# A change to a kernel

A Trainium2 kernel in raw Bass. Each change is traced through the code before it is run; then its result is given, and at the end why.

## The inputs

From the reference program:

~~~python
D_MODEL = 2048
BATCH = 1
SEQ = 512
DEPTH = 1
DEC_BATCH = 8
DEC_SEQ = 4
PAST_LEN = 4096
PAGE_SIZE = 128
HEAD_DIM = 128
N_META = 16
H_ATT = D_MODEL // 256
H_CONV = D_MODEL // 512
H_MLSTM = D_MODEL // 512
D_ATT = H_ATT * HEAD_DIM
D_CONV = H_CONV * HEAD_DIM
D_MLSTM = H_MLSTM * HEAD_DIM
D_MIX = D_ATT + D_CONV + D_MLSTM
CONV_WIDTH = 3
D_FF = 4 * D_MODEL
Q_BLOCK = 128
CHUNK = 128
D_IN = 3 * D_ATT + 3 * D_CONV + 4 * D_MLSTM + 2 * H_MLSTM
ALPHA = (2 * DEPTH) ** 0.25
BETA_INIT = (8 * DEPTH) ** -0.25
SB_SCALE = HEAD_DIM ** -0.5
SB_BIAS_INIT = -6.0
MLSTM_K_SCALE = HEAD_DIM ** -0.5
LN_EPS = 1e-5
RMS_EPS = 1e-6
kernel_name = 'hymba_sb_conv_mlstm_step'
_drawn_inputs = setup_inputs
def setup_inputs(seed: int = 0) -> dict:
    key = jax.random.key(seed)
    ks = jax.random.split(key, 23)
    f32 = jnp.float32
    n_pages = PAST_LEN // PAGE_SIZE
    n_phys = (DEC_BATCH * n_pages * 5) // 4
    def nrm(k, shape, scale=1.0):
        return jax.random.normal(k, shape, f32) * scale
    page_table = jax.random.permutation(ks[4], n_phys)[: DEC_BATCH * n_pages]
    page_table = page_table.reshape(DEC_BATCH, n_pages).astype(jnp.int32)
    return {
        'x_prompt': nrm(ks[0], (BATCH, SEQ, D_MODEL)),
        'x_sample': nrm(ks[1], (DEC_BATCH, DEC_SEQ, D_MODEL)),
        'cache_k': nrm(ks[2], (DEPTH, n_phys, PAGE_SIZE, H_ATT, HEAD_DIM)),
        'cache_v': nrm(ks[3], (DEPTH, n_phys, PAGE_SIZE, H_ATT, HEAD_DIM)),
        'page_table': page_table,
        'state_conv': nrm(ks[5], (DEPTH, DEC_BATCH, CONV_WIDTH - 1, D_CONV)),
        'state_C': nrm(ks[6], (DEPTH, DEC_BATCH, H_MLSTM, HEAD_DIM, HEAD_DIM), 0.1),
        'state_n': nrm(ks[7], (DEPTH, DEC_BATCH, H_MLSTM, HEAD_DIM), 0.1),
        'state_m': nrm(ks[8], (DEPTH, DEC_BATCH, H_MLSTM)),
        'meta_tokens': nrm(ks[9], (N_META, D_MODEL)),
        'w_in': nrm(ks[10], (DEPTH, D_MODEL, D_IN), D_MODEL ** -0.5),
        'sb_bias': SB_BIAS_INIT + nrm(ks[22], (DEPTH, H_ATT), 0.1),
        'conv_w': nrm(ks[11], (DEPTH, CONV_WIDTH, D_CONV), CONV_WIDTH ** -0.5),
        'b_i': nrm(ks[12], (DEPTH, H_MLSTM), 0.1),
        'b_f': 3.0 + nrm(ks[13], (DEPTH, H_MLSTM), 0.5),
        'g_mix': 1.0 + nrm(ks[14], (DEPTH, D_MIX), 0.05),
        'w_out': nrm(ks[15], (DEPTH, D_MIX, D_MODEL), BETA_INIT * D_MIX ** -0.5),
        'ln1_g': 1.0 + nrm(ks[16], (DEPTH, D_MODEL), 0.05),
        'ln1_b': nrm(ks[17], (DEPTH, D_MODEL), 0.02),
        'w_up': nrm(ks[18], (DEPTH, D_MODEL, D_FF), D_MODEL ** -0.5),
        'w_down': nrm(ks[19], (DEPTH, D_FF, D_MODEL), BETA_INIT * D_FF ** -0.5),
        'ln2_g': 1.0 + nrm(ks[20], (DEPTH, D_MODEL), 0.05),
        'ln2_b': nrm(ks[21], (DEPTH, D_MODEL), 0.02),
    }
def setup_inputs(seed=0):
    import zlib
    import numpy as np
    out = dict(_drawn_inputs(seed))
    spreads = {}
    factors = {'ln1_b': 2.687, 'ln2_b': 2.772}
    for name, (base, spread) in spreads.items():
        noise = np.random.default_rng([zlib.crc32(name.encode()), seed]).standard_normal(out[name].shape)
        drawn = base * np.exp(spread * noise) if base else spread * noise
        out[name] = __import__('jax').numpy.asarray(drawn.astype(out[name].dtype))
    for name, factor in factors.items():
        out[name] = (out[name] * factor).astype(out[name].dtype)
    return out
~~~

## The kernel

This version passes the check below. Parts that the changes do not touch are left out, as marked.

~~~python
import math
from contextlib import ExitStack
import concourse.bass as bass
from concourse import mybir
F32 = mybir.dt.float32
F32R = mybir.dt.float32r
I32 = mybir.dt.int32
ALU = mybir.AluOpType
ACT = mybir.ActivationFunctionType
P = 128
D = 2048
KT = D // P
KH = KT // 2
NMETA, SEQ = 16, 512
TP = NMETA + SEQ
NB, NQ = 8, 4
NS = NB * NQ
T = TP + NS
HALF = T // 2
NTT = 5
TAIL = T - 4 * P
TM = T - NMETA
HALF_M = TM // 2
TT = [(t * P, P if t < 4 else TAIL) for t in range(NTT)]
TTM = [(t * P, P if t < 4 else NS) for t in range(NTT)]
HA, HC, HM = 8, 4, 4
HD = 128
NPAGE, PAGE = 32, 128
# ... lines 29 to 35 left out
U_MQ, U_MK, U_MV, U_MO = (3 * HA + 3 * HC + i * HM for i in range(4))
U_GATE = U_MO + HM
COL_GATE = U_GATE * HD
class Chain:
    def __init__(self, eng, sem, base=0):
        self.eng, self.sem, self.base, self.n = eng, sem, base, 0
    def __call__(self, ins):
        self.n += 1
        ins.then_inc(self.sem, 1)
        self.eng.wait_ge(self.sem, self.base + self.n)
# ... lines 46 to 49 left out
def two(ap):
    return ap.rearrange("p (a b) -> p a b", a=2)
def page_of(eng, dram, pages, n):
    return bass.ds(eng.value_load(pages[0:1, bass.ds(n, 1)], min_val=0, max_val=dram["cache_k"].shape[1] - 1), 1)
# ... lines 54 to 58 left out
    return bass.AP(column.tensor, column.offset, [column.ap[0], [0, n]])
NSTEP = 8
NR = PAGE // 32
NJ = HA // 2
ROW = HA * HD
# ... lines 64 to 86 stand in the diff
def value_slot(m):
    return m % VR if m < LAST else (VR, VR + 1, 1, 2, 0)[(m - LAST) % (VR + EXTRA)]
def value_before(m):
    return next((n for n in range(m - 1, -1, -1) if value_slot(n) == value_slot(m)), None)
def value_fill(m):
    return 1 + sum(value_slot(n) == value_slot(m) for n in range(m))
def value_issue(m):
    n = value_before(m)
    return TAIL_SLOT - 2 if m in (LAST, LAST + 1) else (-1 if n is None else n // 2) + LAG
def without_meta(u):
    return u < U_K or U_BC <= u < U_CC or U_MQ <= u < U_MK or U_MO <= u < U_GATE
def half_columns(u, half):
# ... lines 99 to 106 stand in the diff
    keep["prj_sems"] = []
    RAW, WH, STAGE = 3, 3, 3
    XT = 4 * NTT
    with ExitStack() as ctx:
        def sb(name, shape, dt=F32):
            return ctx.enter_context(nc.sbuf_tensor("prj_" + name, shape, dt))
        def sem(name):
            keep["prj_sems"].append(nc.alloc_semaphore("prj_" + name))
            return keep["prj_sems"][-1]
        def ps(name, shape):
            return ctx.enter_context(nc.psum_tensor("prj_" + name, shape, F32))
        xh, xl = sb("xh", [P, KT, T], F32R), sb("xl", [P, KT, T], F32R)
        raw = [sb(f"raw{i}", [P, CK, 2 * P]) for i in range(RAW)]
        wh = [sb(f"wh{i}", [P, CK, 2 * P], F32R) for i in range(WH)]
        wl = [sb(f"wl{i}", [P, CK, 2 * P], F32R) for i in range(WH)]
        stage = [sb(f"stage{i}", [P, T]) for i in range(STAGE)]
# ... lines 123 to 127 left out
        fade, drop, enter = ig, lf, x1[:, 0:NS]
        small = spare[0:HM, 7 * T:7 * T + 96]
        cols = keep["cols"]
        b_col, e_col = (cols[:, i * NTT * HM:(i + 1) * NTT * HM].rearrange("p (t m) -> p t m", t=NTT) for i in range(2))
# ... lines 132 to 139 left out
        aT = base[:, 2 * NR * ROW:2 * NR * ROW + 1024].rearrange("p (s j w c) -> p s j w c", s=NSTEP, j=NJ, w=4)
# ... lines 141 to 143 left out
        page_of_row, lane, key_rows = (sb(x, [P, NB * NSTEP], I32) for x in ("page_of_row", "lane", "key_rows"))
        x_nat = [k_nat[t // 2][:, 2 * (t % 2):2 * (t % 2) + 2, :] for t in range(4)] + [v_nat[:, 0:2, :]]
        x_nat = [x.rearrange("p a n -> p (a n)") for x in x_nat]
        G = ps("G", [P, 4, 512])
        S = ps("S", [P, 2, 512])
        O, X = ps("O", [P, 512]), ps("X", [P, 512])
        BANKS = [G[:, i, :] for i in range(4)] + [S[:, 0, :], S[:, 1, :], O[:, :], X[:, :]]
        x_in = [sem(f"x_in{i}") for i in range(NTT)]
        raw_full = [sem(f"raw_full{i}") for i in range(RAW)]
        stored = [sem(f"stored{i}") for i in range(STAGE)]
        k_in = [sem(f"k_in{i}") for i in range(2)]
        v_in = [sem(f"v_in{i}") for i in range(VR)]
        (x_ps, xh_done, xl_done, scratch_out, hi_done, lo_done, unit0_done, chunk_done, evac_done, consts, small_in, pages_in,
         table_in, kt_done, q_done, qk_done, p_done, dve, a_done, aT_ps, aT_done, av_done, o_copied, oT_ps,
         o_taken, gate_in, gate_dve, gate_act, gate_ps, gate_out, att_in) = (sem(x) for x in (
             "x_ps xh_done xl_done scratch_out hi_done lo_done unit0_done chunk_done evac_done consts small_in pages_in "
             "table_in kt_done q_done qk_done p_done dve a_done aT_ps aT_done av_done o_copied oT_ps "
             "o_taken gate_in gate_dve gate_act gate_ps gate_out att_in").split())
        v_in += [sem(f"v_last{i}") for i in range(EXTRA)]
# ... lines 163 to 174 stand in the diff
                eng.wait_ge(lo_done, n - RAW + 1)
            if gate_chunk(n):
                k0 = 8 * (n - QCHUNK)
                src = w_in[:, k0:k0 + 8, COL_GATE + 8 - P:COL_GATE + 8]
# ... lines 179 to 185 stand in the diff
        def _(sp):
            meta, xp = dram["meta_tokens"], dram["x_prompt"][0]
            xs = dram["x_sample"].rearrange("b q d -> (b q) d")
            load_w(sp, 0)
            for t, (t0, r) in enumerate(TT):
                if t == 0:
                    sp.dma_start(x_nat[0][0:NMETA, :], meta).then_inc(x_in[0], 16)
                    sp.dma_start(x_nat[0][NMETA:P, :], xp[0:P - NMETA, :]).then_inc(x_in[0], 16)
                elif t < 4:
                    sp.dma_start(x_nat[t], xp[t0 - NMETA:t0 - NMETA + P, :]).then_inc(x_in[t], 16)
                else:
                    sp.dma_start(x_nat[4][0:NMETA, :], xp[SEQ - NMETA:SEQ, :]).then_inc(x_in[4], 16)
                    sp.dma_start(x_nat[4][NMETA:TAIL, :], xs).then_inc(x_in[4], 16)
            def load_v(m):
                if value_before(m) is not None:
                    sp.wait_ge(av_done, value_before(m) + 1)
                elif m >= LAST:
                    sp.wait_ge(kt_done, NB * NSTEP - 1)
                step, half = divmod(m, 2)
                b, s = divmod(step, NSTEP)
                for q in range(2):
                    src = dram["cache_v"][0][page_of(sp, dram, pages, b * NPAGE + 8 * (2 * half + q) + s)].rearrange("a t h d -> (a t) (h d)")
                    sp.dma_start(value(m, q), src).then_inc(v_in[value_slot(m)], 16)
            def load_gates():
                sp.wait_ge(qk_done, NB * NSTEP)
                is_stored(sp, U_GATE)
                gates = dram["prj_scratch"][U_GATE]
# ... lines 213 to 218 left out
            def load_heads():
                sp.wait_ge(kt_done, NB * NSTEP)
                sp.dma_start(bias8, every_partition(dram["sb_bias"], HA)).then_inc(att_in, 16)
                for h in range(2):
                    for j, u in enumerate((U_Q, U_K, U_V)):
                        is_stored(sp, u + h)
                        sp.dma_start(keep["heads"][h][j], dram["prj_scratch"][u + h]).then_inc(att_in, 16)
            for n in range(1, RAW):
                load_w(sp, n)
            sp.dma_start(pages[:, :], dram["page_table"].rearrange("(a b) n -> a (b n)", a=1)).then_inc(pages_in, 16)
# ... lines 229 to 235 stand in the diff
                if k == -QCHUNK:
                    sp.wait_ge(pages_in, 16)
# ... lines 238 to 245 stand in the diff
                    if value_issue(m) == k:
                        load_v(m)
                if k == TAIL_SLOT + 2:
                    load_heads()
# ... lines 250 to 253 left out
                sp.dma_start(dram["m_sample"][0].rearrange("b m -> m b"), small[:, 80:80 + NB]).then_inc(gate_out, 16)
            sp.wait_ge(gate_act, 3)
            sp.dma_start(dram["gate_scratch"][:, T:T + NS], enter).then_inc(gate_out, 16)
            sp.wait_ge(gate_out, 64)
# ... lines 258 to 264 stand in the diff
            G_.memset(ident[:, :], 0.0).then_inc(consts, 1)
            po.wait_ge(consts, 1)
            G_.affine_select(out=ident[:, :], in_=ident[:, :], compare_op=ALU.not_equal, fill=1.0, base=0,
                             pattern=[[-1, P]], channel_multiplier=1).then_inc(consts, 1)
# ... lines 269 to 274 left out
            for quarter in range(4):
                ins = G_.iota(lane[32 * quarter:32 * (quarter + 1), :], pattern=[[0, NB * NSTEP]], base=0, channel_multiplier=1)
# ... lines 277 to 283 left out
            with nc.allow_non_contiguous_dma("128 words"):
                bias = dram["sb_bias"]
                for j in range(NJ):
                    for w in range(4):
                        for g in range(2):
                            row = 32 * j + 8 * w + NQ * g
# ... lines 290 to 292 left out
            for n in range(NB * NSTEP):
                if n < 2:
                    po.wait_ge(chunk_done, 4 + 5 * n)
# ... lines 296 to 300 left out
            po.wait_ge(kt_done, NB * NSTEP)
# ... lines 302 to 312 left out
            G_.memset(mask_tail[0:NMETA, 512:TP], 1.0).then_inc(consts, 1)
# ... lines 314 to 316 left out
            G_.affine_select(out=mask_tail[:, 0:512], in_=mask_tail[:, 0:512], compare_op=ALU.is_ge, fill=0.0,
                             base=NMETA - 1, pattern=[[0, 512]], channel_multiplier=-1)
# ... lines 319 to 321 left out
        def _(pe):
            mm, tr = nc.tensor.matmul, nc.tensor.transpose
            pe.wait_ge(consts, 2)
            for t, (t0, r) in enumerate(TT):
                pe.wait_ge(x_in[t], 32 if t in (0, 4) else 16)
                for g in range(4):
# ... lines 328 to 330 left out
                        pe.wait_ge(xl_done, n - 7)
                    for k in range(4):
                        last = tr(BANKS[n % 8][:, k * r:(k + 1) * r], x_nat[t][0:r, (4 * g + k) * P:(4 * g + k + 1) * P],
                                  ident[0:r, 0:r])
# ... lines 335 to 365 stand in the diff
            def scores(k):
                b, s = divmod(k, NSTEP)
                pe.wait_ge(kt_done, k + 1)
                if s == 0:
# ... lines 370 to 378 left out
            def weigh(k):
                b, s = divmod(k, NSTEP)
# ... lines 381 to 383 left out
                for half in range(2):
                    m = 2 * k + half
                    pe.wait_ge(v_in[value_slot(m)], 32 * value_fill(m))
                    for q in range(2):
                        quarter = 2 * half + q
                        for j in range(NJ):
                            last = mm(O[32 * j:32 * j + 2 * NQ, 0:2 * HD], aT[:, s, j, quarter, :],
                                      value(m, q)[:, 2 * HD * j:2 * HD * (j + 1)],
                                      start=(s == 0 and quarter == 0), stop=(s == NSTEP - 1 and quarter == 3))
                    last.then_inc(av_done, 1)
            def turn(b, half):
                pe.wait_ge(a_done, b + 1)
                if b + half > 0:
                    pe.wait_ge(aT_done, 2 * b + half)
                if b > 1 and half == 0:
                    pe.wait_ge(o_taken, b - 1)
                for s in range(4):
                    last = tr(X[:, s * P:(s + 1) * P], prob[:, (4 * half + s) * P:(4 * half + s + 1) * P], ident[:, :])
                last.then_inc(aT_ps, 1)
# ... lines 403 to 408 left out
            def turn_gates():
                pe.wait_ge(p_done, 2 * NB)
                pe.wait_ge(gate_dve, 2)
                pe.wait_ge(gate_act, 3)
                for n, row in enumerate((gap, drop)):
                    for t, (t0, r) in enumerate(TT):
                        tr(S[0:r, 0, 64 * n + HM * t:64 * n + HM * (t + 1)], row[:, t0:t0 + r], ident[0:HM, 0:HM])
# ... lines 416 to 431 stand in the diff
                    turn_gates()
            turn_output(NB - 1)
        @block.scalar
        def _(ac):
            A = nc.scalar.activation
            def high(n):
                ac.wait_ge(raw_full[n % RAW], 16 * (n // RAW + 1))
                if n >= WH:
                    ac.wait_ge(chunk_done, n - WH + 1)
# ... lines 441 to 443 left out
            for x in stage:
                A(x[:, 0:NMETA], ident[:, 0:NMETA], ACT.Copy, scale=0.0)
            for n in range(XT):
                t, g = divmod(n, 4)
                t0, r = TT[t]
# ... lines 449 to 476 stand in the diff
                    ac.wait_ge(evac_done, HA)
                else:
                    ac.wait_ge(qk_done, NSTEP * b)
                for quarter in range(4):
                    for db in range(4):
                        out = qd[32 * quarter:32 * (quarter + 1), :, 0, db, 8 * quarter:8 * quarter + NQ]
                        row, j = out.ap[0], out.ap[1]
                        out = bass.AP(out.tensor, out.offset, [row, j, [4 * 32 + NQ, 2], [1, NQ]])
                        ins = A(out, qs[32 * db:32 * (db + 1), :, NQ * b:NQ * (b + 1)].rearrange("p (j g) q -> p j g q", g=2), ACT.Copy)
                ins.then_inc(q_done, 1)
            def probabilities(b, half):
                ac.wait_ge(qk_done, NSTEP * b + 4 * half + 4)
                if b == 0 and half == 0:
                    ac.wait_ge(small_in, 16 * 8 * NJ)
                if b > 0 and half == 0:
                    ac.wait_ge(aT_ps, 2 * b)
                A(prob[:, 512 * half:512 * (half + 1)].rearrange("p (s i r) -> p s r i", s=4, r=NR),
                  S[:, half, :].rearrange("p (s r i) -> p s r i", s=4, r=NR), ACT.Sigmoid, bias=brow[:, 0:1], scale=SCALE).then_inc(p_done, 1)
            def weights(b, half):
                ac.wait_ge(aT_ps, 2 * b + half + 1)
                if b > 0 and half == 0:
                    ac.wait_ge(av_done, 2 * NSTEP * b)
                A(aT[:, 4 * half:4 * half + 4, :, :, :].rearrange("p s j w c -> p (s j w c)"), X[:, :], ACT.Copy).then_inc(aT_done, 1)
            def output(b):
                ac.wait_ge(av_done, 2 * NSTEP * (b + 1))
                if b > 0:
                    ac.wait_ge(oT_ps, b)
                A(o_sb[:, :], O[:, 0:2 * HD], ACT.Copy).then_inc(o_copied, 1)
            loaded = RAW
            for k in range(-QCHUNK, NSLOT):
                b, s = divmod(k, NSTEP)
                late, turning = divmod(k - LAG, NSTEP)
                if s == 0 and 1 <= b <= NB:
# ... lines 510 to 532 stand in the diff
                if k == TAIL_SLOT + 3:
                    ac.wait_ge(gate_dve, 1)
                    A(lf, cf, ACT.Exp).then_inc(gate_act, 1)
                    ac.wait_ge(gate_act, 1)
                    A(x1, lf, ACT.Ln, bias=1.0).then_inc(gate_act, 1)
                if k == TAIL_SLOT + 4:
                    ac.wait_ge(gate_dve, 2)
                    A(drop, m_run, ACT.Exp, scale=-1.0)
                    A(enter, f[:, 0:NS], ACT.Exp)
                    A(small[:, 64:64 + NB], f[:, NQ - 1:NS:NQ], ACT.Exp).then_inc(gate_act, 1)
            output(NB - 1)
        @block.vector
        def _(dv):
# ... lines 546 to 569 left out
            def kept(b, half):
                dv.wait_ge(p_done, 2 * b + half + 1)
# ... lines 572 to 583 left out
            def take_output(b):
                dv.wait_ge(oT_ps, b + 1)
                for g in range(2):
                    src = X[:, g * HD:(g + 1) * HD].rearrange("p (j c) -> p j c", j=NJ)[:, :, NQ * g:NQ * (g + 1)]
# ... lines 588 to 625 left out
            for k in range(-QCHUNK, NSLOT):
                b, s = divmod(k, NSTEP)
                late, turning = divmod(k - LAG, NSTEP)
# ... lines 629 to 645 left out
def phase_mix(nc, dram, keep, rest):
# ... lines 647 to 649 left out
    with ExitStack() as ctx:
        def sb(name, shape, dt=F32):
            return ctx.enter_context(nc.sbuf_tensor("mix_" + name, shape, dt))
        def sem(name):
            return ctx.enter_context(nc.semaphore("mix_" + name))
        def ps(name, shape):
            return ctx.enter_context(nc.psum_tensor("mix_" + name, shape, F32))
# ... lines 657 to 671 left out
        cols = sb("cols", [P, 2 * NTT * HM + HM + HA])
# ... lines 673 to 690 left out
        first = [sum(wide[0:k]) for k in range(NTT)]
# ... lines 692 to 707 left out
        G = [ps(f"G{i}", [P, 2, 512]) for i in range(2)]
        B4, B5, B6, B7 = (ps(f"B{i}", [P, 512]) for i in range(4, 8))
        S45 = [B4, B5]
        AT = [G[0][:, i, :] for i in range(2)]
# ... lines 712 to 730 left out
        SPREAD = (G[1][:, 0, :], G[1][:, 1, :], B5, B6)
# ... lines 732 to 740 left out
        def _(sp):
# ... lines 742 to 771 left out
            for m in range(HM):
                sp.dma_start(m_row[:, m, :], every_partition(rows[m, 0:T], T)).then_inc(rows_in, 16)
                sp.dma_start(sbc[:, m, :], every_partition(rows[m, T:T + NS], NS)).then_inc(rows_in, 16)
            for u in range(2):
                sp.dma_start(w_raw[:, u, :, :], dram["w_out"][0][:, u * P:(u + 1) * P].rearrange("(k p) n -> p k n", p=P))\
                    .then_inc(w_in, 16)
# ... lines 778 to 783 left out
            sp.wait_ge(w_in, 32)
        @block.tensor
        def _(pe):
# ... lines 787 to 818 left out
            def turn(i):
                h, n = divmod(i, NTT)
                t = ORDER[n]
                r = TT[t][1]
                pe.wait_ge(a_done, i + 1)
                if i >= 2:
                    pe.wait_ge(aT_done, i - 1)
                if n == 0:
                    pe.wait_ge(kv_act, h + 1)
                    mm(B6[:, 320:320 + NS], along_row(tn[0:TAIL, h:h + 1], P), ident[0:TAIL, NMETA:TAIL], start=True, stop=True)
                for k in range(t + 1):
                    kr = TT[k][1]
                    last = tr(AT[i % 2][0:kr, k * r:(k + 1) * r], attn[i % 3][0:r, k * P:k * P + kr], ident[0:r, 0:r])
                last.then_inc(aT_ps, 1)
# ... lines 833 to 872 left out
            def similar(m, k):
                q_T, k_T, v_T, o_T = mls[m % 2]
                k0, kr = TT[k]
# ... lines 876 to 878 left out
                end = T if k == 4 else TP
# ... lines 880 to 885 left out
            def gather(m):
# ... lines 887 to 890 left out
                for t, (t0, r) in enumerate(TT):
                    if t < 4:
                        for k in range(t + 1):
                            k0 = TT[k][0]
                            mm(N[t], ws[k][:, t0 - k0:t0 - k0 + P], v[:, k, :], start=(k == 0), stop=(k == t))
                    else:
                        mm(N[4][0:TAIL, :], ws[4][0:TAIL, :], v[0:TAIL, 4, :], start=True, stop=False)
                        for k in range(4):
                            k0 = TT[k][0]
# ... lines 900 to 971 left out
            for h in range(KT):
                if h >= len(SPREAD):
                    pe.wait_ge(norm_done, h - len(SPREAD) + 1)
                out, row = SPREAD[h % len(SPREAD)][:, 0:HALF_M], root_row(h)
                mm(out, along_row(ident_r[:, row:row + 1], P), rs_hi[:, :], start=True, stop=False)
                mm(out, along_row(ident_r[:, row:row + 1], P), rs_lo[:, :], start=False, stop=True).then_inc(bc_ps, 1)
# ... lines 978 to 980 left out
        def _(ac):
            A = nc.scalar.activation
            step = Chain(ac, act)
            def sigmoid(i):
# ... lines 985 to 999 left out
                else:
                    bank = S45[(t + 1) % 2]
# ... lines 1002 to 1005 left out
            def copy_aT(i):
# ... lines 1007 to 1009 left out
                bank = AT[i % 2]
                ac.wait_ge(aT_ps, i + 1)
                if t == 4:
# ... lines 1013 to 1015 left out
                    A(attnT4[0:r, 4, :], bank[0:r, 4 * r:5 * r], ACT.Copy).then_inc(aT_done, 1)
# ... lines 1017 to 1043 left out
            def square(h):
                if h >= len(sq):
                    ac.wait_ge(sq_ps, 1)
                A(sq[h % len(sq)], hT[:, h, NMETA:T], ACT.Square).then_inc(sq_done, 1)
# ... lines 1048 to 1053 left out
            for m in range(HM):
# ... lines 1055 to 1070 left out
                if m == 2:
                    ac.wait_ge(w_in, 32)
# ... lines 1073 to 1096 left out
                for b in range(NB):
                    col = NMETA + NQ * b + NQ - 1
# ... lines 1099 to 1118 left out
            for c in range(2):
                A(sd[c], G[1][:, c, 0:HALF_M], ACT.Sqrt, scale=1.0 / HD, bias=eps[:, 0:1]).then_inc(sd_done, 1)
# ... lines 1121 to 1125 left out
        def _(dv):
            V = nc.vector
            step = Chain(dv, dve)
            step(V.tensor_copy(cols[:, :], keep["cols"]))
# ... lines 1130 to 1153 left out
            for i in range(ITEMS + 4):
# ... lines 1155 to 1161 left out
                if n == 3 and h < HA:
# ... lines 1163 to 1165 left out
                    V.tensor_tensor(hT[:, h, TP:T], own[:, :], B6[:, 256 + NMETA:256 + TAIL], ALU.add).then_inc(tail_done, 1)
# ... lines 1167 to 1187 left out
            def arguments(m, places):
                for n in places:
                    k = ML_ORDER[n]
                    k0, kr = TT[k]
                    end = T if k == 4 else TP
                    V.tensor_scalar(w[m % 2][k][0:kr, :], m_row[0:kr, m, k0:end], b_col[0:kr, k, m:m + 1], 0.0, ALU.add, ALU.min)\
                        .then_inc(e_arg, 1)
            def weights(m, n):
                k = ML_ORDER[n]
                k0, kr = TT[k]
                wk, out = w[m % 2][k], ws[k]
                dv.wait_ge(e_done, NTT * m + n + 1)
                if k == 4:
                    step(V.tensor_tensor(wk[0:kr, :], wk[0:kr, :], mask_tail_le[:, :], ALU.mult))
                else:
                    step(V.tensor_tensor(wk[:, 0:P], wk[:, 0:P], mask_le[:, :], ALU.mult))
                dv.wait_ge(sml_ps, 4 * m + max(n, 1))
                if k == 0:
                    V.tensor_tensor(out[:, 0:512], wk[:, 0:512], SCORE[0], ALU.mult)
                    ins = V.tensor_tensor(out[:, 512:TP], wk[:, 512:TP], B5[:, 0:NMETA], ALU.mult)
                else:
                    ins = V.tensor_tensor(out[0:kr, :], wk[0:kr, :], SCORE[k][0:kr, :], ALU.mult)
                ins.then_inc(w_done, 1)
# ... lines 1211 to 1288 left out
        def _(po):
# ... lines 1290 to 1314 left out
            for h in range(HA):
                po.wait_ge(kv_act, h + 1)
                for n, name in ((1, "k"), (0, "v")):
                    prompt, sample = dram[name + "_prompt"][0, 0], dram[name + "_sample"][0]
                    src = kvn[h % 2]
                    po.dma_start(prompt[0:512, h, :].rearrange("(t p) d -> p t d", p=P), src[:, n, 0:4, :]).then_inc(kv_out[h % 2], 16)
                    po.dma_start(prompt[512:TP, h, :], src[0:NMETA, n, 4, :]).then_inc(kv_out[h % 2], 16)
                    po.dma_start(sample[:, :, h, :].rearrange("b q d -> (b q) d"), src[NMETA:TAIL, n, 4, :]).then_inc(kv_out[h % 2], 16)
# ... lines 1323 to 1345 left out
NPASS = 2 * KT
# ... lines 1347 to 1352 left out
def phase_out(nc, dram, keep, big):
# ... lines 1354 to 1356 left out
    with ExitStack() as ctx:
# ... lines 1358 to 1370 left out
        def sem(name):
            return ctx.enter_context(nc.semaphore("out_" + name))
# ... lines 1373 to 1381 left out
        G = big["G"]
        R, SQ = G[3], G[2]
        SPREAD = [x[:, i, 0:HALF_M] for x in (R, SQ) for i in range(2)]
# ... lines 1385 to 1395 left out
        def _(sp):
            w_out = dram["w_out"][0].rearrange("(k p) n -> p k n", p=P)
            w_up = dram["w_up"][0].rearrange("(k p) n -> p k n", p=P)
            def load_w(n):
                src, u = (w_out, n % KT) if n < NPASS else (w_up, n - NPASS)
                for i, ks in enumerate(HALF_K):
                    sp.wait_ge(lo_done, 2 * (n - 2) + i + 1)
                    sp.dma_start(raw[n % 2][:, ks, :], src[:, ks, u * P:(u + 1) * P]).then_inc(raw_full[n % 2], 16)
            def load_x(j):
# ... lines 1405 to 1407 left out
                at = NMETA + c * HALF_M
# ... lines 1409 to 1439 left out
        def _(pe):
# ... lines 1441 to 1455 left out
            def spread(h):
                if h >= len(SPREAD):
                    pe.wait_ge(norm_done, h - len(SPREAD) + 1)
                row = along_row(ident_r[:, root_row(h):root_row(h) + 1], P)
                mm(SPREAD[h % len(SPREAD)], row, root_hi[:, :], start=True, stop=False)
                mm(SPREAD[h % len(SPREAD)], row, root_lo[:, :], start=False, stop=True).then_inc(bc_ps, 1)
# ... lines 1462 to 1697 left out
CH = 6
NBLK = DFF // (2 * P)
NUP = NBLK - 2
NCHK = NUP // CH
NPAIR = KT // 2
def phase_ff(nc, dram, keep, big):
    xh, xl, raw, ring_h, ring_l, y, G = (big[x] for x in ("xh", "xl", "raw", "ring_h", "ring_l", "y", "G"))
# ... lines 1705 to 1717 left out
    with ExitStack() as ctx:
        def sem(name):
            return ctx.enter_context(nc.semaphore("ff_" + name))
        u2 = keep["small"][:, 0:FB * TM].rearrange("p (a n) -> p a n", a=FB)
        HI, LO = xh + big["th"], xl + big["tl"]
# ... lines 1723 to 1727 left out
        def over(name, shape, at, dt=F32):
# ... lines 1729 to 1735 left out
        SUMS = ("T1", "T3", "T2", "T4")
        COMBOS = 7
# ... lines 1738 to 1755 left out
        X = [[G[2 * i + d // 2][:, d % 2, :] for d in range(DOWN)] for i in range(2)]
# ... lines 1757 to 1779 left out
        def part(slot, kp):
# ... lines 1781 to 1803 left out
        def weights_in(g, role):
            if g < NUP:
                return raw_full[role], 16 * (g + 2)
            place, times = five_at(g, role)
# ... lines 1808 to 1814 left out
        def block_u(b, k, c):
            at = 4 + 2 * (1 - k) + c
# ... lines 1817 to 1821 left out
        def sum_of(b, name):
            at = SUMS.index(name)
# ... lines 1824 to 1832 left out
        def _(sp):
# ... lines 1834 to 1842 left out
            def load_role(g, role):
# ... lines 1844 to 1847 left out
                k0, cols = 1 + CH * chunk, slice((2 * p + role // 2) * P, (2 * p + role // 2 + 1) * P)
                landed, to = five_full[five_at(g, role)[0]], weights_of(g, role)
                if in_halves(g, role):
                    for i in range(2):
                        sp.dma_start(to[:, :, P * i:P * (i + 1)], w_pairs[:, role % 2, k0 + i:k0 + CH:2, cols]).then_inc(landed, 16)
                else:
                    sp.dma_start(to.rearrange("p a (b n) -> p (a b) n", n=P), w_pairs[:, role % 2, k0:k0 + CH, cols]).then_inc(landed, 16)
# ... lines 1855 to 1861 left out
            def fill_window(chunk, n, j):
                at = 2 * COMBOS * chunk + 2 * n + j
# ... lines 1864 to 1967 left out
            for d in range(DOWN):
                sp.dma_start(ys[:, QUARTERS[d]], out_s[NS * d:NS * (d + 1), :]).then_inc(stored, 16)
            for t in range(NT - 1):
                sp.wait_ge(end_dve, DVE_AT[f"out {t}"])
                sp.dma_start(yp[tokens(t), :], out[t]).then_inc(stored, 16)
            for d in range(DOWN):
                sp.wait_ge(end_dve, DVE_AT[f"out 3.{d}"])
                sp.dma_start(yp[tokens(3), QUARTERS[d]], out[3][:, QUARTERS[d]]).then_inc(stored, 16)
            for q in range(4):
                sp.wait_ge(raw_full[q], 16 * NBLK)
            sp.wait_ge(stored, 16 * (DOWN + NT - 1 + DOWN))
        @block.tensor
        def _(pe):
# ... lines 1981 to 2012 left out
            def seven(g):
                banks, wide = banks_of(g), g < NUP
                v = g - NUP
                for n, (role, x) in enumerate(PRODUCTS):
# ... lines 2017 to 2031 left out
                    if wide:
                        hi, lo, nk = HI[x], LO[x], KH
                    else:
# ... lines 2035 to 2037 left out
                        at = 2 * COMBOS * chunk + 2 * n
                        hi, lo = (window[:, (at + j) % NSLOTS, :, :] for j in range(2))
                        nk = CH
# ... lines 2041 to 2060 left out
            def down_last(base):
# ... lines 2062 to 2064 left out
                for t in range(NT):
                    if t >= 2:
                        pe.wait_ge(end_dve, DVE_AT[f"centre {t - 2}"])
                    for d in range(DOWN):
# ... lines 2069 to 2073 left out
                        bank = X[t % 2][d]
# ... lines 2075 to 2095 left out
        def _(ac):
            A = nc.scalar.activation
            def high(n, src, wide=True):
# ... lines 2099 to 2104 left out
                A(ring(ring_h, n, wide), src, ACT.Copy).then_inc(hi_done, 1)
            def take(m, out):
                A(two(out), G[m][:, :, 0:HALF_M], ACT.Copy).then_inc(copied, 1)
# ... lines 2108 to 2140 left out
            def copy(out, bank, g, n):
                ac.wait_ge(up_done, product_at(g, n))
                A(out, bank, ACT.Copy).then_inc(copied, 1)
# ... lines 2144 to 2165 left out
            for g in range(NUP):
                b, banks = block_of(g), banks_of(g)
# ... lines 2168 to 2217 left out
        def _(dv):
            V = nc.vector
            def low(n, src, wide=True):
                dv.wait_ge(hi_done, n + 1)
                V.tensor_tensor(ring(ring_l, n, wide), src, ring(ring_h, n, wide).bitcast(F32), ALU.subtract).then_inc(lo_done, 1)
            def relu_square(x):
                V.scalar_tensor_tensor(x, x, 0.0, x, ALU.max, ALU.mult).then_inc(relu_done, 1)
            def add_first(t):
                dv.wait_ge(down_ps, t + 1)
                out = two(y[:, first_tile(t), :])
                V.scalar_tensor_tensor(out, G[2 + t % 2][:, :, 0:HALF_M], 1.0 / ALPHA, out, ALU.mult, ALU.add).then_inc(y_done, 1)
# ... lines 2229 to 2316 left out
            for g in range(NUP):
                b, banks = block_of(g), banks_of(g)
# ... lines 2319 to 2340 left out
            def to_y(out, src):
                V.scalar_tensor_tensor(out, src, 1.0 / ALPHA, out, ALU.mult, ALU.add).then_inc(y_done, 1)
# ... lines 2343 to 2347 left out
            for v in range(NVISIT):
                g = NUP + v
                p, banks = v % NPAIR, banks_of(g)
# ... lines 2351 to 2444 left out
            for d, cols in enumerate(QUARTERS):
                if d == 3:
                    root(3)
                V.scalar_tensor_tensor(out[3][:, cols], X[1][d], mv[:, 4:5], gain[:, cols], ALU.subtract, ALU.mult).then_inc(end_dve, 1)
# ... lines 2449 to 2475 left out
def phase_mlp(nc, dram, keep):
    with ExitStack() as ctx:
# ... lines 2478 to 2485 left out
            tiles = [nc.alloc_sbuf_tensor_at(f"big_x{n}{i}", [P, KH, HALF_M], F32R, offset=big["at"] + (at + j) * COMBO)[:, :, :]
                     for i, at in enumerate(COMBO_AT)]
            big["x" + n], big["t" + n] = tiles[0:4], tiles[4:7]
        big["G"] = [ctx.enter_context(nc.psum_tensor(f"big_G{i}", [P, 2, 512], F32)) for i in range(4)]
# ... lines 2490 to 2499 left out
def program(nc, dram):
    with ExitStack() as ctx:
        def sb(name, shape, dt=F32):
            return ctx.enter_context(nc.sbuf_tensor(name, shape, dt))
# ... lines 2504 to 2528 left out
def kernel(**inputs):
# ... lines 2530 to 2533 left out
    arrays, dram = {}, {}
# ... lines 2535 to 2537 left out
        dram[name] = nc.dram_tensor("in_" + name, a.shape, mybir.dt.from_np(a.dtype), kind="ExternalInput").ap()
    for name, shape in _OUTS:
        dram[name] = nc.dram_tensor("out_" + name, shape, F32, kind="ExternalOutput").ap()
    dram["x_scratch"] = nc.dram_tensor("x_scratch", (2, P, KT, T), F32, kind="Internal").ap()
    dram["prj_scratch"] = nc.dram_tensor("prj_scratch", (NUNIT, P, T), F32, kind="Internal").ap()
# ... lines 2543 to 2548 left out
~~~

## The check

Each version is built for the chip and then run in the instruction-level simulator with its race detector on. The run must end, and the outputs must be finite and agree with the reference within bounds. A version can fail by a data race, a semaphore race, a deadlock, NaN or inf, wrong values, a read of memory that it has not written, or a refusal by the build. The simulator fills memory that was never written with NaN and refuses most reads of bytes that still belong to an earlier tile. The race detector takes semaphore waits and drains, with what follows from them, as order. Queue order serves between TensorE's matmuls and transposes, except in the row-tile case below; on another engine it does not order a compute instruction's write after an earlier compute instruction's read, whatever the distance. It also counts as data races, when nothing orders them, two engines on one PSUM bank and 32-partition quadrant, reads included; two matmuls from different row tiles of one tiling mode into one bank and quadrant; and two Pool instructions in which different Q7 cores both read or both write the same 16 partitions, the cores being counted from each operand's start partition. A wait on an engine's compute instruction covers its earlier compute instructions. Most reads of SBUF or PSUM bytes last written under another tensor's name are refused, padding included.

## Change 1, to the kernel above

~~~diff
--- before.py
+++ after.py
@@ -64,23 +64,29 @@
 NUNIT = 53
 GATE_ROW = 120
 CK = 4
-NCHUNK = 4 * (NUNIT // 2) + 2
-QCHUNK = 4 * (HA // 2)
+NQPAIR = HA // 2
+QCHUNK = 4 * NQPAIR
+NWHOLE = 4 * (NUNIT // 2) + 2
+NCHUNK = NWHOLE + QCHUNK
+GATE_AT = HA
+NPLACE = NUNIT + HA
 LAG = NSTEP + 1
 NSLOT = NB * NSTEP + LAG
-LIGHT = 4
+LIGHT = 8
 TAIL_SLOT = NB * NSTEP
 def first_chunk(k):
     if k <= LAG:
         return QCHUNK + k
-    if k <= NB * NSTEP + 1:
-        return QCHUNK + LAG + (NCHUNK - QCHUNK - LAG - LIGHT) * (k - LAG) // (NB * NSTEP + 1 - LAG)
-    return NCHUNK - LIGHT + LIGHT * (k - NB * NSTEP - 1) // (LAG - 1)
+    if k <= TAIL_SLOT + 1:
+        whole = 2 * (NWHOLE - QCHUNK - LAG)
+        work = (whole + QCHUNK - LIGHT) * (k - LAG) // (TAIL_SLOT + 1 - LAG)
+        return QCHUNK + LAG + work // 2 if work <= whole else NWHOLE + work - whole
+    return NCHUNK - LIGHT + LIGHT * (k - TAIL_SLOT - 1) // (LAG - 1)
 def chunks_of(k):
     return range(max(0, first_chunk(k)), min(NCHUNK, first_chunk(k + 1)))
 def pair_and_part(n):
     return divmod(n if n < QCHUNK else n - 2, 4)
-SPILL_AT = 7
+SPILL_EVERY = 6
 NLOAD = 2 * NB * NSTEP
 LAST = NLOAD - 2 * NSTEP
 VR, EXTRA = 3, 2
@@ -99,8 +105,23 @@
     if without_meta(u):
         return slice(NMETA + half * HALF_M, NMETA + (half + 1) * HALF_M)
     return slice(half * HALF, (half + 1) * HALF)
-def place(u):
-    return HA if u == U_GATE else u if u < HA else u + 1
+def pair_units(p):
+    return 2 * (p - NUNIT // 2 if p >= NUNIT // 2 else p)
+def pair_halves(p):
+    return (1,) if p < NQPAIR else (0, 1) if p < NUNIT // 2 else (0,)
+def pair_banks(p, j):
+    if p < NQPAIR:
+        return (2 * j + 1 - p % 2,)
+    return (2 * j, 2 * j + 1) if p < NUNIT // 2 else (2 * j + p % 2,)
+def place(p, j):
+    return 2 * p + j + (1 if p >= NQPAIR else 0)
+def pair_of_place(n):
+    return divmod(n if n < GATE_AT else n - 1, 2)
+def places_of(u):
+    if u == U_GATE:
+        return (GATE_AT,)
+    p, j = divmod(u, 2)
+    return (place(p, j), place(p + NUNIT // 2, j)) if u < HA else (place(p, j),)
 def phase_project(nc, dram, keep):
     ident, qs, o_dec = (keep[x] for x in ("ident", "qs", "o_dec"))
     base = keep["base"]
@@ -163,12 +184,14 @@
         block = ctx.enter_context(nc.Block())
         def gate_chunk(n):
             return QCHUNK <= n < QCHUNK + 2
-        def unit_chunks(u):
-            return QCHUNK + 2 if u == U_GATE else 4 * (u // 2) + 4 + (2 if u >= HA else 0)
+        def chunks_until(n):
+            p, j = pair_of_place(n)
+            return QCHUNK + 2 if n == GATE_AT else 4 * p + 4 + (2 if p >= NQPAIR else 0)
         def ending(k):
-            return [u for u in range(NUNIT) if unit_chunks(u) - 1 in chunks_of(k)]
+            return [n for n in range(NPLACE) if chunks_until(n) - 1 in chunks_of(k)]
         def is_stored(eng, u):
-            eng.wait_ge(stored[place(u) % STAGE], 16 * (place(u) // STAGE + 1))
+            for n in places_of(u):
+                eng.wait_ge(stored[n % STAGE], 16 * (n // STAGE + 1))
         w_in = dram["w_in"][0].rearrange("(k p) n -> p k n", p=P)
         def load_w(eng, n):
             if n >= RAW:
@@ -179,7 +202,8 @@
                 out = flat(raw[n % RAW][:, :, :]).rearrange("p (k n) -> p k n", k=8)
             else:
                 p, part = pair_and_part(n)
-                src = w_in[:, CK * part:CK * part + CK, 2 * P * p:2 * P * (p + 1)]
+                col = P * pair_units(p)
+                src = w_in[:, CK * part:CK * part + CK, col:col + 2 * P]
                 out = raw[n % RAW][:, :, :]
             eng.dma_start(out, src).then_inc(raw_full[n % RAW], 16)
         @block.sync
@@ -229,7 +253,7 @@
             def spill_x(n):
                 half, g = divmod(n, 4)
                 sp.wait_ge(xl_done, XT)
-                sp.wait_ge(chunk_done, SPILL_AT + n)
+                sp.wait_ge(chunk_done, first_chunk(LAG + SPILL_EVERY * n))
                 sp.dma_start(dram["x_scratch"][half][:, 4 * g:4 * g + 4, :], (xl if half else xh)[:, 4 * g:4 * g + 4, :].bitcast(F32))\
                     .then_inc(scratch_out, 16)
             for k in range(-QCHUNK, NSLOT):
@@ -238,8 +262,8 @@
                     sp.wait_ge(x_ps, XT)
                     for m in range(VR):
                         load_v(m)
-                if 0 <= k + QCHUNK < 8:
-                    spill_x(k + QCHUNK)
+                if k >= LAG and (k - LAG) % SPILL_EVERY == 0 and (k - LAG) // SPILL_EVERY < 8:
+                    spill_x((k - LAG) // SPILL_EVERY)
                 if k == TAIL_SLOT:
                     load_gates()
                 for m in range(VR, NLOAD):
@@ -258,7 +282,7 @@
             sp.wait_ge(att_in, 112)
             sp.wait_ge(scratch_out, 16 * 8)
             for i in range(STAGE):
-                sp.wait_ge(stored[i], 16 * len(range(i, NUNIT, STAGE)))
+                sp.wait_ge(stored[i], 16 * len(range(i, NPLACE, STAGE)))
         @block.gpsimd
         def _(po):
             G_ = nc.gpsimd
@@ -335,31 +359,41 @@
                     last.then_inc(x_ps, 1)
             pe.wait_ge(xh_done, XT)
             pe.wait_ge(xl_done, XT)
-            def product_of(n, u, j, nk, width, k0, first, end):
+            def product_of(n, u, j, halves, banks, nk, width, k0, first, end):
                 w_hi = flat(wh[n % WH][:, :, :]).rearrange("p (k n) -> p k n", k=nk)
                 w_lo = flat(wl[n % WH][:, :, :]).rearrange("p (k n) -> p k n", k=nk)
                 m = slice(j * P, (j + 1) * P) if width == 2 * P else slice(0, P)
-                for half in range(2):
+                for half, bank in zip(halves, banks):
                     cols = half_columns(u, half)
-                    out = G[:, 2 * j + half, 0:cols.stop - cols.start]
+                    out = G[:, bank, 0:cols.stop - cols.start]
                     for k in range(nk):
                         mm(out, w_hi[:, k, m], xh[:, k0 + k, cols], start=(first and k == 0), stop=False)
                         mm(out, w_hi[:, k, m], xl[:, k0 + k, cols], start=False, stop=False)
                         last = mm(out, w_lo[:, k, m], xh[:, k0 + k, cols], start=False, stop=(end and k == nk - 1))
                 return last
+            def bank_free(p, j):
+                if p == NQPAIR:
+                    pe.wait_ge(evac_done, GATE_AT + 1)
+                elif p >= 2 and (p < NQPAIR or p >= NUNIT // 2 + 2):
+                    pe.wait_ge(evac_done, place(p - 2, j) + 1)
+                elif p == NUNIT // 2 + 1:
+                    pe.wait_ge(evac_done, place(p - 2, j) + 1)
+                elif p > NQPAIR:
+                    pe.wait_ge(evac_done, place(p - 1, j) + 1)
             def chunk(n):
                 pe.wait_ge(lo_done, n + 1)
                 if gate_chunk(n):
                     g = n - QCHUNK
                     if g == 0:
-                        pe.wait_ge(evac_done, HA - 1)
-                    product_of(n, U_GATE, 0, 8, P, 8 * g, g == 0, g == 1).then_inc(chunk_done, 1)
+                        pe.wait_ge(evac_done, place(NQPAIR - 1, 0) + 1)
+                    product_of(n, U_GATE, 0, (0, 1), (0, 1), 8, P, 8 * g, g == 0, g == 1).then_inc(chunk_done, 1)
                 else:
                     p, part = pair_and_part(n)
                     for j in range(2):
-                        if part == 0 and p > 0:
-                            pe.wait_ge(evac_done, place(U_GATE) + 1 if 2 * p == HA else place(2 * (p - 1) + j) + 1)
-                        last = product_of(n, 2 * p + j, j, CK, 2 * P, CK * part, part == 0, part == 3)
+                        if part == 0:
+                            bank_free(p, j)
+                        last = product_of(n, pair_units(p) + j, j, pair_halves(p), pair_banks(p, j), CK, 2 * P, CK * part,
+                                          part == 0, part == 3)
                         if part == 3 and j == 0:
                             last.then_inc(unit0_done, 1)
                     last.then_inc(chunk_done, 1)
@@ -416,16 +450,20 @@
                 tr(S[0:NB, 0, 32:32 + HM], small[:, 64:64 + NB], ident[0:HM, 0:HM]).then_inc(gate_ps, 1)
             for k in range(-QCHUNK, NSLOT):
                 b, s = divmod(k - LAG, NSTEP)
-                if b >= 0 and s == 0:
+                if b > 0 and s == 0:
                     turn(b, 0)
                 for n in chunks_of(k):
                     chunk(n)
-                if b >= 0 and s == 0:
+                if b == 0 and s == 0:
+                    turn(b, 0)
+                if b > 0 and s == 0:
                     turn(b, 1)
                 if b > 0 and s == 1:
                     turn_output(b - 1)
                 if 0 <= k < NB * NSTEP:
                     scores(k)
+                if b == 0 and s == 0:
+                    turn(b, 1)
                 if b >= 0:
                     weigh(k - LAG)
                 if k == TAIL_SLOT + 5:
@@ -449,28 +487,35 @@
                 ac.wait_ge(x_ps, n + 1)
                 A(xh[:, 4 * g:4 * g + 4, t0:t0 + r], BANKS[n % 8][:, 0:4 * r].rearrange("p (k r) -> p k r", k=4),
                   ACT.Copy).then_inc(xh_done, 1)
-            def evac(u):
-                if u % 2 == 0 and u != U_GATE:
-                    ac.wait_ge(unit0_done, u // 2 + 1)
-                else:
-                    ac.wait_ge(chunk_done, unit_chunks(u))
-                at = half_columns(u, 0).start
-                banks = G[:, 2 * (u % 2):2 * (u % 2) + 2, 0:(T - at) // 2]
-                if u < HA:
-                    A(qs[:, u, :], G[:, 2 * (u % 2) + 1, HALF_M - NS:HALF_M], ACT.Copy)
-                n = place(u)
+            def evac(n):
+                ac.wait_ge(chunk_done, chunks_until(n)) if n == GATE_AT or pair_of_place(n)[1] == 1 else \
+                    ac.wait_ge(unit0_done, pair_of_place(n)[0] + 1)
                 if n >= STAGE:
                     ac.wait_ge(stored[n % STAGE], 16 * (n // STAGE))
-                out = two(stage[n % STAGE][:, at:T])
+                row = stage[n % STAGE]
+                p, j = pair_of_place(n)
+                u = U_GATE if n == GATE_AT else pair_units(p) + j
+                if u >= HA:
+                    at = half_columns(u, 0).start
+                    first = 0 if n == GATE_AT else 2 * j
+                    out, banks = two(row[:, at:T]), G[:, first:first + 2, 0:(T - at) // 2]
+                else:
+                    half, bank = pair_halves(p)[0], pair_banks(p, j)[0]
+                    out, banks = row[:, half_columns(u, half)], G[:, bank, 0:HALF_M]
+                    if half == 1:
+                        A(qs[:, u, :], G[:, bank, HALF_M - NS:HALF_M], ACT.Copy)
                 if U_MO <= u < U_GATE:
                     ins = A(out, banks, ACT.Sigmoid)
                 else:
                     ins = A(out, banks, ACT.Copy, scale=(SCALE if U_MK <= u < U_MV else 1.0))
                 ins.then_inc(evac_done, 1)
-            def store(u):
-                n = place(u)
+            def store(n):
+                p, j = pair_of_place(n)
+                u = U_GATE if n == GATE_AT else pair_units(p) + j
+                half = pair_halves(p)
+                cols = slice(0, T) if n == GATE_AT or len(half) == 2 else slice(NMETA + HALF_M, T) if half == (1,) else slice(0, NMETA + HALF_M)
                 ac.wait_ge(evac_done, n + 1)
-                ac.dma_start(dram["prj_scratch"][u], stage[n % STAGE][:, :]).then_inc(stored[n % STAGE], 16)
+                ac.dma_start(dram["prj_scratch"][u][:, cols], stage[n % STAGE][:, cols]).then_inc(stored[n % STAGE], 16)
             def queries(b):
                 if b == 0:
                     ac.wait_ge(xl_done, XT)
@@ -510,23 +555,25 @@
                     probabilities(b - 1, 1)
                 if s == 0 and 0 <= b < NB:
                     queries(b)
-                if late >= 0 and turning == 0:
-                    if late > 0:
-                        output(late - 1)
+                if late > 0 and turning == 0:
+                    output(late - 1)
                     weights(late, 0)
                 if s == 4 and 0 <= b < NB:
                     probabilities(b, 0)
                 ahead = list(chunks_of(k + 1))
                 for n in ahead[0:1]:
                     high(n)
-                if late >= 0 and turning == 0:
+                if late > 0 and turning == 0:
                     weights(late, 1)
-                for u in ending(k):
-                    evac(u)
+                for n in ending(k):
+                    evac(n)
                 for n in ahead[1:]:
                     high(n)
-                for u in ending(k):
-                    store(u)
+                for n in ending(k):
+                    store(n)
+                if late == 0 and turning == 0:
+                    for half in range(2):
+                        weights(0, half)
                 while loaded < min(NCHUNK, first_chunk(k + 2) + RAW):
                     load_w(ac, loaded)
                     loaded += 1
~~~

### Trace

1. The hunks, in order.
   - Constants: NCHUNK becomes 122, `LIGHT` 8, `first_chunk` gets a half-chunk section. This sets the chunks per slot.
   - Pair and place helpers: query units split into a half-1 pass (pairs 0..3) and a half-0 pass (pairs 26..29). They touch G banks and stage indices.
   - `chunks_until`, `ending`, `is_stored`, `load_w`: places replace units; the `w_in` column comes from `pair_units`.
   - `spill_x`: now every 6 slots from slot 9, waiting on `chunk_done`.
   - Final `stored` count runs to NPLACE.
   - `product_of`, `bank_free`, `chunk`: selected halves and banks, waits on `evac_done`.
   - PE slot loop: `turn(0, 0)` and `turn(0, 1)` move within slot 9.
   - `evac`, `store`: stage rows, `qs`, half-column stores to `prj_scratch`.
   - Scalar slot loop: `weights(0, ·)` moves to the end of slot 9.

2. Constants by hand. NUNIT = 53, so NWHOLE = 4·26 + 2 = 106, QCHUNK = 16, NCHUNK = 122, LAG = 9, TAIL_SLOT = 64, NSLOT = 73. In `first_chunk`, whole = 2·(106 − 25) = 162 and work = 170·(k − 9)//56.
   - k = 9 gives 25; k = 10: work 3, 26; k = 11: work 6, 28.
   - k = 36: 170·27//56 = 81, 65; k = 37: 85, 67. Two chunks.
   - k = 62: 170·53//56 = 160, 105; k = 63: 9180//56 = 163, 107.
   - k = 64: 9350//56 = 166, 110; k = 65: 170, 114.
   - k = 66: 115; k = 73: 122.
   All 122 chunks are issued once and the function rises steadily. Slot 62 holds 105..106, slot 63 holds 107..109, slot 64 holds 110..113, and slots 65..72 one each.

3. Can the ring of three raw buffers feed four chunks in one slot? The scalar queue prepares slot k+1 during slot k: `ahead = list(chunks_of(k + 1))`, then `high(n)` for each. `high` begins with `ac.wait_ge(raw_full[n % RAW], 16 * (n // RAW + 1))`. Only after all of them, at the end of the slot, comes `while loaded < min(NCHUNK, first_chunk(k + 2) + RAW): load_w(ac, loaded)`.
   - End of slot 61: the bound is first_chunk(63) + 3 = 110, so 0..109 are loaded. Slot 62's highs are 107, 108, 109, all covered.
   - End of slot 62: the bound is first_chunk(64) + 3 = 113, so the last load issued is 112.
   - Slot 63: `ahead` is 110, 111, 112, 113. `high(113)` waits for raw_full[113 % 3 = 2] ≥ 16·(37 + 1) = 608.
   - Buffer 2 has received chunks 2, 5, ..., 110. That is 37 loads, or 592.
   The load that brings 608 is `load_w(ac, 113)`, which stands later on the same scalar queue. The wait precedes the DMA issue that would satisfy it.

4. Could another engine load chunk 113? The sync engine issues `load_w(sp, 0)` and `for n in range(1, RAW): load_w(sp, n)`; the scalar side starts at `loaded = RAW` and increments once per load. A second load of 113 elsewhere would also break the 16-per-load count. The Trainium skill's DMA page says semaphore waits happen on the issuing sequencer before dispatch, so the scalar stream does not reach the later `dma_start`. The suspicion stands.

5. Was a ratio above 3 possible earlier in the run? A slot needs at most RAW = 3 chunks. The whole-chunk section advances by at most 2 per slot (work grows by 3 or 4, halved). Slot 63 has 3. Only slot 64 has 4, because 170 = 3·56 + 2 and the second extra unit falls at x = 56. The old schedule advanced 77 chunks over 56 slots, never more than 2, so the ring was sufficient there.

6. Does something before slot 63 fail first? G banks: pairs 0 and 2 use banks 1 and 3, pairs 1 and 3 use banks 0 and 2. Pair 2 waits for `place(0, j) + 1`, pair 3 for pair 1's. The gate uses banks 0 and 1; `place(NQPAIR - 1, 0) + 1` = 7 covers place 4 (pair 2, bank 1) and place 6 (pair 3, bank 0). Pair 4 waits for 9, which covers the gate and all of pair 3. Pairs 5..25 wait for the preceding pair of the same j. Pair 26 (banks 0, 2) waits for pair 25, as does pair 27 (banks 1, 3). These close through `bank_free`.

7. Stage rows: `evac(n)` waits for stored[n % 3] ≥ 16·(n // 3), exactly the earlier stores of that slot. A half-1 evacuation writes columns 288..559 and the store sends those; half 0 writes 16..287 and the store sends 0..287. The first 16 columns are zeroed by `A(x[:, 0:NMETA], ident[:, 0:NMETA], ACT.Copy, scale=0.0)`. Other units without meta rewrite 16..559 only. A key unit later writes 0..15 of its row and that is stored as meta values; a query row's first 16 columns may then hold old data, but they are written bytes. Whether a reader uses them lies in omitted lines.

8. `qs` is filled in places 0..7, each with half 1, from bank columns 240..271, the 32 sample columns. `queries(0)` waits `evac_done` ≥ HA = 8, which is all of them.

9. Slot 9: PE runs chunk 25, `turn(0, 0)`, `scores(9)`, `turn(0, 1)`, and `weigh(0)`. `turn(0, 1)` waits aT_done 1, from `weights(0, 0)` at the end of scalar slot 9. Before that the scalar needs `high(27)`, so chunk_done 25, that is chunk 24 from slot 8, and evacuations of slot 9. No cycle back to `turn(0, 1)` appears in printed lines.

10. Spills: slot 9 + 6n, n = 0..7, last slot 51. Each waits for chunks of earlier slots only, for instance chunk_done 25 at slot 9; these do not depend on value loads of later slots. Closed.

11. Consequences of step 3. PE can run chunks 110..112, then `chunk(113)` waits `lo_done` ≥ 114. That needs the high of 113, which the scalar never reaches. The vector engine and the sync engine's final waits on `stored` starve too. The stop holds on every schedule.

12. Weighing: bank reuse and stage handling close on the printed waits, and the query meta columns are a lesser doubt. The scalar wait for raw chunk 113 ahead of its own load is certain. Forecast: the kernel hangs near slot 63 with the scalar queue on `raw_full[2]`.

Verdict before the run: it deadlocks (chance of passing: 3 in 100).

### Result

The version deadlocked.

~~~text
DeadlockException: Deadlock detected!
simulate(): machine quiescent with 44 timeline(s) still parked — deadlock:
  core 0 I-13804: parked on SemWait { wait: SyncWait { sync_type: semaphore, id: 135, ant_name: Some("prj_aT_ps"), wait_mode: sem_ge_imm, wait_value: Some(10), wait_reg: None }, receive_overhead_ns: 8 }
  core 0 I-14670: parked on SemWait { wait: SyncWait { sync_type: semaphore, id: 131, ant_name: Some("prj_qk_done"), wait_mode: sem_ge_imm, wait_value: Some(42), wait_reg: None }, receive_overhead_ns: 7 }
  core 0 I-2025: parked on SemWait { wait: SyncWait { sync_type: semaphore, id: 137, ant_name: Some("prj_av_done"), wait_mode: sem_ge_imm, wait_value: Some(65), wait_reg: None }, receive_overhead_ns: 0 }
  core 0 I-4065: parked on SemWait { wait: SyncWait { sync_type: semaphore, id: 129, ant_name: Some("prj_kt_done"), wait_mode: sem_ge_imm, wait_value: Some(43), wait_reg: None }, receive_overhead_ns: 8 }
  core 0 I-9594: parked on SemWait { wait: SyncWait { sync_type: semaphore, id: 124, ant_name: Some("prj_evac_done"), wait_mode: sem_ge_imm, wait_value: Some(36), wait_reg: None }, receive_overhead_ns: 29 }
[cut]
~~~

## Trying a fix

The message stops in slot 41, before the slot that step 3 faults. `evac_done` 36 is `bank_free(18, 0)`, waiting for place 35; `aT_ps` 10 is the scalar queue in `weights(4, 1)`. With `LIGHT = 8`, work goes from 97 to 100, so slot 41 holds chunks 73 and 74, and chunk 74 starts pair 18. It precedes `turn(4, 1)`, which must raise `aT_ps` to 10; the evacuation of place 35 stands behind `weights(4, 1)`. Slots 49 and 57 repeat this with chunks 85, 86 and 97, 98. Slot 64 also holds four chunks, step 3's fault. The old schedule gave every turning slot one chunk. A repair must restore that and allow at most three chunks per slot. `LIGHT = 10` makes work exactly 3 per slot and does both; moving `evac` ahead of `weights(late, 1)` in the scalar queue would by itself leave slot 64.

~~~diff
--- before.py
+++ after.py
@@ -73,5 +73,5 @@
 LAG = NSTEP + 1
 NSLOT = NB * NSTEP + LAG
-LIGHT = 8
+LIGHT = 10
 TAIL_SLOT = NB * NSTEP
 def first_chunk(k):
~~~

Work becomes 168 over 56 slots, so each turning slot from 17 to 57 advances 12b to 12b + 1: one chunk. Slots 63 and 64 hold three each, ending at 112; the last eight slots take ten, at most two each, with one in slot 65. Pairs 26 to 29 find their banks evacuated in earlier slots. The risks are the left-out vector loop with three chunks in a slot, and a race in the tail that the deadlock hid. Chance of passing: 80 in 100.

The patched version passed the check.

The run confirms that `LIGHT = 10` passes; it was not run on a chip, and no run tested slot 64 alone. The patch cures both stops, keeps the split passes and adds no wait. It moves two half-pass chunks into the last eight slots. "every turning slot one chunk" is false: old slot 65 held none. "must restore that" is too strong: `evac` before `weights(late, 1)` breaks this cycle too, though slot 64 would then need its own repair. The patch leaves that order as it is, so a later schedule with such a slot would stop again.

## Why change 1 failed

The rule comes from the code: two in-order streams stop when each waits for a later instruction of the other. The old kernel had the same order, but its rate of 77 over 56 put one chunk in each slot 9 + 8b up to 57, and the last section of its `first_chunk` put none in 65, so no such slot both ended and began a pair. A chip would hang too, since nothing else raises those semaphores.

The trace in hindsight. Right outcome by a wrong cause: the run stopped in slot 41. Step 3 decided the forecast; its arithmetic holds, but slot 63 was not reached. That second fault is real in the code. The patched version lacks it, because `first_chunk(64)` = 109 and `first_chunk(65)` = 112 leave slot 64 with chunks 109 to 111, all loaded by the end of slot 62.

Step 6 is false: "These close through `bank_free`"; pair 18's wait is half of the cycle. Step 11 is false: "PE can run chunks 110..112"; TensorE stops before chunk 74. Step 12 is false: "hangs near slot 63 with the scalar queue on `raw_full[2]`"; it parks in `weights(4, 1)`. Step 9 traced the turning order in slot 9 alone. Step 7's doubt about the meta columns rested on left-out lines; the patched version keeps those stores and its outputs agree with the reference.

To carry over. When a change alters which chunks a slot holds, check each slot in which one engine's bank-free wait falls between two steps that another engine's stream interleaves with its evacuation. Look for a slot that both ends one pair and begins the next, in every turning slot and not only the first.
